# Re-layout of the FFN up-projection weight staging: three two-row staging pages per step, a four-block `w_up` host layout and a six-deep raw-page ring

A Trainium2 kernel in Tile, reviewed for correctness before it was run.

## The reference

~~~python
import jax, jax.numpy as jnp
from jax import lax
import numpy as np
D_MODEL = 1024
BATCH = 1
SEQ = 2048
DEPTH = 1
LRU_HEADS = 16
LRU_HEAD_DIM = 64
D_LRU = LRU_HEADS * LRU_HEAD_DIM
SC_GROUPS = 8
SC_GROUP_DIM = 64
D_SC = SC_GROUPS * SC_GROUP_DIM
D_MIX = D_LRU + D_SC
D_IN = 2 * D_LRU + 3 * D_SC
LRU_CONV_WIDTH = 4
SC_CONV_WIDTH = 3
RG_C = 8.0
D_FF = 3 * D_MODEL
FFN_CONV_WIDTH = 3
EPS = 1e-6
kernel_name = "hymba_style_rglru_shortconv_convffn"
def rms_norm(x, g):
    xf = x.astype(jnp.float32)
    y = xf * lax.rsqrt(jnp.mean(xf * xf, axis=-1, keepdims=True) + EPS)
    return (y * g.astype(jnp.float32)).astype(x.dtype)
def causal_dwconv(x, w):
    k_width = w.shape[0]
    s = x.shape[1]
    xp = jnp.pad(x, ((0, 0), (k_width - 1, 0), (0, 0)))
    y = xp[:, 0:s] * w[0]
    for k in range(1, k_width):
        y = y + xp[:, k:k + s] * w[k]
    return y
def rg_lru(x, wa, ba, wx, bx, lam):
    bsz, s, c = x.shape
    xh = x.reshape(bsz, s, LRU_HEADS, LRU_HEAD_DIM)
    r = jax.nn.sigmoid(jnp.einsum('bshi,hij->bshj', xh, wa).reshape(bsz, s, c) + ba)
    i = jax.nn.sigmoid(jnp.einsum('bshi,hij->bshj', xh, wx).reshape(bsz, s, c) + bx)
    log_a = -RG_C * r.astype(jnp.float32) * jax.nn.softplus(-lam.astype(jnp.float32))
    a = jnp.exp(log_a)
    mult = jnp.sqrt(-jnp.expm1(2.0 * log_a))
    b = mult * (i * x).astype(jnp.float32)
    def combine(left, right):
        a1, b1 = left
        a2, b2 = right
        return a1 * a2, a2 * b1 + b2
    _, h = lax.associative_scan(combine, (a, b), axis=1)
    return h.astype(x.dtype)
def setup_inputs(seed: int = 0) -> dict:
    key = jax.random.key(seed)
    ks = jax.random.split(key, 20)
    f32 = jnp.float32
    res_scale = (2.0 * DEPTH) ** -0.5
    x = jax.random.normal(ks[0], (BATCH, SEQ, D_MODEL), f32)
    norm1_g = 1.0 + 0.02 * jax.random.normal(ks[1], (DEPTH, D_MODEL), f32)
    w_in = jax.random.normal(ks[2], (DEPTH, D_MODEL, D_IN), f32) * D_MODEL ** -0.5
    lru_conv_w = jax.random.normal(ks[3], (DEPTH, LRU_CONV_WIDTH, D_LRU), f32) * LRU_CONV_WIDTH ** -0.5
    lru_conv_b = 0.02 * jax.random.normal(ks[4], (DEPTH, D_LRU), f32)
    lru_wa = jax.random.normal(ks[5], (DEPTH, LRU_HEADS, LRU_HEAD_DIM, LRU_HEAD_DIM), f32) * LRU_HEAD_DIM ** -0.5
    lru_ba = 0.02 * jax.random.normal(ks[6], (DEPTH, D_LRU), f32)
    lru_wx = jax.random.normal(ks[7], (DEPTH, LRU_HEADS, LRU_HEAD_DIM, LRU_HEAD_DIM), f32) * LRU_HEAD_DIM ** -0.5
    lru_bx = 0.02 * jax.random.normal(ks[8], (DEPTH, D_LRU), f32)
    u = jax.random.uniform(ks[9], (DEPTH, D_LRU), f32, minval=0.9, maxval=0.999)
    a0 = u ** (1.0 / RG_C)
    lru_lambda = jnp.log(a0) - jnp.log1p(-a0)
    sc_conv_w = jax.random.normal(ks[10], (DEPTH, SC_CONV_WIDTH, D_SC), f32) * SC_CONV_WIDTH ** -0.5
    w_out = jax.random.normal(ks[11], (DEPTH, D_MIX, D_MODEL), f32) * D_MIX ** -0.5 * res_scale
    norm2_g = 1.0 + 0.02 * jax.random.normal(ks[12], (DEPTH, D_MODEL), f32)
    w_up = jax.random.normal(ks[13], (DEPTH, D_MODEL, 2 * D_FF), f32) * D_MODEL ** -0.5
    ffn_conv_w = jax.random.normal(ks[14], (DEPTH, FFN_CONV_WIDTH, 2 * D_FF), f32) * FFN_CONV_WIDTH ** -0.5
    w_down = jax.random.normal(ks[15], (DEPTH, D_FF, D_MODEL), f32) * D_FF ** -0.5 * res_scale
    final_g = 1.0 + 0.02 * jax.random.normal(ks[16], (D_MODEL,), f32)
    return {"x": x, "norm1_g": norm1_g, "w_in": w_in, "lru_conv_w": lru_conv_w,
            "lru_conv_b": lru_conv_b, "lru_wa": lru_wa, "lru_ba": lru_ba, "lru_wx": lru_wx,
            "lru_bx": lru_bx, "lru_lambda": lru_lambda, "sc_conv_w": sc_conv_w, "w_out": w_out,
            "norm2_g": norm2_g, "w_up": w_up, "ffn_conv_w": ffn_conv_w, "w_down": w_down,
            "final_g": final_g}
def reference(x, norm1_g, w_in, lru_conv_w, lru_conv_b, lru_wa, lru_ba, lru_wx, lru_bx,
              lru_lambda, sc_conv_w, w_out, norm2_g, w_up, ffn_conv_w, w_down, final_g):
    splits = [D_LRU, 2 * D_LRU, 2 * D_LRU + D_SC, 2 * D_LRU + 2 * D_SC]
    for l in range(DEPTH):
        h = rms_norm(x, norm1_g[l])
        z = jnp.einsum('bsd,de->bse', h, w_in[l])
        lru_x, lru_gate, sc_b, sc_c, sc_x = jnp.split(z, splits, axis=-1)
        lru_x = causal_dwconv(lru_x, lru_conv_w[l]) + lru_conv_b[l]
        y_lru = rg_lru(lru_x, lru_wa[l], lru_ba[l], lru_wx[l], lru_bx[l], lru_lambda[l]) \
            * jax.nn.gelu(lru_gate)
        y_sc = sc_b * causal_dwconv(sc_c * sc_x, sc_conv_w[l])
        y_mix = jnp.concatenate([y_lru, y_sc], axis=-1)
        x = x + jnp.einsum('bse,ed->bsd', y_mix, w_out[l])
        h = rms_norm(x, norm2_g[l])
        u = causal_dwconv(jnp.einsum('bsd,df->bsf', h, w_up[l]), ffn_conv_w[l])
        gate, up = jnp.split(u, 2, axis=-1)
        x = x + jnp.einsum('bsf,fd->bsd', jax.nn.gelu(gate) * up, w_down[l])
    return rms_norm(x, final_g)
_drawn_inputs = setup_inputs
def setup_inputs(seed=0):
    import zlib
    import numpy as np
    out = dict(_drawn_inputs(seed))
    spreads = {}
    factors = {'norm1_g': 3.493,
     'lru_ba': 55.859,
     'lru_bx': 57.883,
     'norm2_g': 17.363,
     'final_g': 8.176,
     'lru_conv_b': 5.713}
    for name, (base, spread) in spreads.items():
        noise = np.random.default_rng([zlib.crc32(name.encode()), seed]).standard_normal(out[name].shape)
        drawn = base * np.exp(spread * noise) if base else spread * noise
        out[name] = __import__('jax').numpy.asarray(drawn.astype(out[name].dtype))
    for name, factor in factors.items():
        out[name] = (out[name] * factor).astype(out[name].dtype)
    return out
~~~

## The kernel before

This version passed the check below.

~~~python
from contextlib import ExitStack
import concourse.bass as bass
import concourse.tile as tile
from concourse import mybir
from concourse._compat import with_exitstack
F32 = mybir.dt.float32
F32R = mybir.dt.float32r
AF = mybir.ActivationFunctionType
ALU = mybir.AluOpType
P = 128
D = 1024
S = 2048
KC = D // P
T = 1024
NB = 512
NH = S // T
NLRU = 8
NSC = 4
NFF = 24
UNITS = [(u[0], int(u[1])) for u in "L0 L1 S0 L2 L3 S1 L4 L5 L6 L7 S2 S3".split()]
EPS = 1e-6
HP = 120
HALVES = (slice(0, P // 2), slice(P // 2, P))
HW = 90
HE = 30
WARM = 9
NOUT = NLRU + NSC
NI = NFF // 2
NO = NOUT // 2
W_OPS = ["W21", "W11", "W22", "W12"]
S_OPS = ["S1", "S2", "S3", "S4"]
F_OPS = ["B11", "B21", "B22", "T1", "T2", "T3", "T4"]
SWEEPS = [
    ("W11", "B11", True),
    ("S1", "T1", False),
    ("S2", "T2", True),
    ("W12", "B21", False),
    ("S3", "T3", True),
    ("S4", "B22", False),
    ("W22", "T4", True),
]
TAKEN = [
    [("11", 1, False)],
    [("12", 1, False), ("22", -1, False)],
    [("12", 1, False)],
    [("11", 1, True)],
    [("22", -1, True)],
    [("12", 1, True)],
    [("21", -1, True)],
]
PLACE = {"11": (0, 0), "12": (0, 1), "21": (1, 0), "22": (1, 1)}
SUMS = [("S1", "W21", "W22"), ("S3", "W21", "W11"), ("S2", "W11", "S1"), ("S4", "W12", "S2")]
O_G1, O_G2, O_GF = 0, 8, 16
O_LCW = 24
O_LCB = O_LCW + 32
O_BA = O_LCB + 8
O_BX = O_BA + 8
O_LAM = O_BX + 8
O_SCW = O_LAM + 8
O_FCW = O_SCW + 12
NPAR = O_FCW + 144
@with_exitstack
def block_kernel(
    ctx: ExitStack,
    tc: tile.TileContext,
    xT: bass.AP,
    w_in: bass.AP,
    w_gate: bass.AP,
    w_out: bass.AP,
    w_up: bass.AP,
    w_down: bass.AP,
    par: bass.AP,
    yT: bass.AP,
):
    nc = tc.nc
    ctx.enter_context(tc.manual_schedule(engines={mybir.EngineType.PE, mybir.EngineType.SP, mybir.EngineType.Pool}))
    cp = ctx.enter_context(tc.tile_pool(name="cp", bufs=1))
    sb = ctx.enter_context(tc.tile_pool(name="sb", bufs=1))
    ub = ctx.enter_context(tc.tile_pool(name="ub", bufs=1))
    dr = ctx.enter_context(tc.tile_pool(name="dr", bufs=1, space=bass.MemoryType.DRAM))
    pp = ctx.enter_context(tc.tile_pool(name="pp", bufs=8, space=bass.MemoryType.PSUM))
    g1 = cp.tile([P, KC], F32, name="g1")
    nc.scalar.dma_start(g1, par[:, :KC])
    prm = cp.tile([P, NPAR - KC], F32, name="prm")
    ones = cp.tile([P, P], F32, name="ones")
    nc.gpsimd.memset(ones, 1.0 / D)
    ones_r = cp.tile([P, P], F32R, name="ones_r")
    nc.scalar.activation(ones_r, ones, AF.Copy)
    eps = cp.tile([P, 1], F32, name="eps")
    nc.gpsimd.memset(eps, EPS)
    c8 = cp.tile([P, NLRU], F32, name="c8")
    nc8 = cp.tile([P, NLRU], F32, name="nc8")
    xl_halo = cp.tile([P, NLRU, 3], F32, name="xl_halo")
    dz = cp.tile([P, NLRU], F32, name="dz")
    mark = dz[:, 0:1]
    h_last = cp.tile([P, NLRU], F32, name="h_last")
    p_halo = cp.tile([P, NSC, 2], F32, name="p_halo")
    u_halo = cp.tile([P, 2 * NFF, 2], F32, name="u_halo")
    def blocks(name, ops, n):
        return {o: [dr.tile([P, 2, NB], F32, name=f"{name}_{o}_{k}") for k in range(n // 2)] for o in ops}
    y_d = [blocks(f"y_d{h}", F_OPS, NO) for h in range(NH)]
    f_d = [blocks(f"f_d{h}", F_OPS, NI) for h in range(NH)]
    so_d = blocks("so_d", S_OPS, NO)
    sd_d = blocks("sd_d", S_OPS, NI)
    x2_d = [[dr.tile([2, P, T], F32, name=f"x2_d{h}_{m}") for m in range(KC // 2)] for h in range(NH)]
    x3_d = [dr.tile([2, P, T], F32, name=f"x3_d{m}") for m in range(KC // 2)]
    def col(o):
        return g1[:, o : o + 1] if o < KC else prm[:, o - KC : o - KC + 1]
    def page(name, tag, bufs):
        return sb.tile([P, 2, NB], F32, name=name, tag=tag, bufs=bufs)
    def act(name):
        return page(name, "act", 28)
    def wpage(name):
        return page(name, "w", 10)
    def tmp(name):
        return page(name, "tmp", 7)
    def big(name, side):
        return ub.tile([P, T + 3], F32, name=name, tag="ab"[side], bufs=2)
    def raw_tile(name):
        return sb.tile([P, 3, NB], F32, name=name, tag="wr", bufs=4)
    def pst(name):
        return pp.tile([P, NB], F32, name=name, tag="ps")
    def pst2(name):
        return [pst(f"{name}_b{b}") for b in range(T // NB)]
    def flat(t):
        return t.rearrange("p a b -> p (a b)")
    def r32(ap):
        return ap.bitcast(F32R)
    def blk(b):
        return slice(b * NB, (b + 1) * NB)
    def decay_rates(z):
        t = cp.tile([P, NLRU], F32, name="dt")
        e = cp.tile([P, NLRU], F32, name="de")
        s2 = cp.tile([P, NLRU], F32, name="ds2")
        lam = prm[:, O_LAM - KC : O_LAM - KC + NLRU]
        nc.vector.tensor_scalar(z, lam, -1.0, None, ALU.mult)
        nc.vector.tensor_tensor(z, z, lam, ALU.max)
        nc.scalar.activation(t, z, AF.Tanh, scale=1.0 / 16.0)
        nc.vector.tensor_scalar(e, t, 1.0, None, ALU.add)
        nc.vector.reciprocal(e, e)
        nc.vector.tensor_scalar(t, t, -1.0, 1.0, ALU.mult, ALU.add)
        nc.vector.tensor_tensor(e, e, t, ALU.mult)
        for _ in range(3):
            nc.vector.tensor_tensor(e, e, e, ALU.mult)
        nc.vector.tensor_scalar(t, e, 2.0, None, ALU.add)
        nc.vector.reciprocal(t, t)
        nc.vector.tensor_tensor(t, t, e, ALU.mult)
        nc.vector.tensor_tensor(s2, t, t, ALU.mult)
        nc.vector.tensor_scalar(e, s2, 1.0 / 21.0, None, ALU.mult)
        for k in range(9, 0, -1):
            nc.vector.scalar_tensor_tensor(e, e, 1.0 / (2 * k + 1), s2, ALU.add, ALU.mult)
        nc.vector.scalar_tensor_tensor(e, e, 1.0, t, ALU.add, ALU.mult)
        nc.vector.tensor_scalar(t, lam, -1.0, 0.0, ALU.mult, ALU.max)
        nc.vector.scalar_tensor_tensor(t, e, 2.0, t, ALU.mult, ALU.add)
        nc.vector.tensor_scalar(c8, t, 8.0, None, ALU.mult)
        nc.vector.tensor_scalar(nc8, t, -8.0, None, ALU.mult)
    waiting = []
    pieces = []
    adds = []
    ready = []
    def defer(n, dst, src):
        waiting.append([n, dst, src])
    def tick():
        for w in waiting:
            w[0] -= 1
        due = [w for w in waiting if w[0] <= 0]
        waiting[:] = [w for w in waiting if w[0] > 0]
        for _, dst, src in due:
            nc.sync.dma_start(dst, src)
    def split(hi, lo, src):
        nc.scalar.activation(r32(hi), src, AF.Copy)
        nc.vector.tensor_tensor(r32(lo), src, hi, ALU.subtract)
    def mm3(ps, w, x, first, last):
        (whi, wlo), (xhi, xlo) = w, x
        for i, (a, b) in enumerate(((whi, xhi), (whi, xlo), (wlo, xhi))):
            nc.tensor.matmul(ps, r32(a), r32(b), start=(first and i == 0), stop=(last and i == 2))
    gate_w = []
    def load_gates():
        gate_w.append(flat(tmp("gw")).rearrange("p (c k) -> p c k", c=NLRU))
        nc.sync.dma_start(gate_w[0], w_gate.rearrange("c p k -> p c k"))
    def load_parts(src, name, parts, tile_=None):
        tile_ = raw_tile(f"wr_{name}") if tile_ is None else tile_
        raw = flat(tile_)[:, :T]
        hi = flat(wpage(f"wh_{name}"))
        lo = flat(wpage(f"wl_{name}"))
        n = T // parts
        for i in range(parts):
            ks = slice(i * n, (i + 1) * n)
            nc.sync.dma_start(raw[:, ks], src[:, ks])
            with tc.high_priority(offset=HW):
                split(hi[:, ks], lo[:, ks], raw[:, ks])
            yield hi, lo
    def load_weights(src, name):
        out = next(load_parts(src, name, 1))
        tick()
        return out
    def wcol(hl, k):
        s = slice(k * P, (k + 1) * P)
        return hl[0][:, s], hl[1][:, s]
    def product_step(ps, w, x, first, last):
        (whi, wlo), (xhi, xlo) = w, x
        for i, (a, b) in enumerate(((whi, xhi), (whi, xlo), (wlo, xhi))):
            for t in range(T // NB):
                nc.tensor.matmul(
                    ps[t], r32(a), r32(b[:, blk(t)]), start=(first and i == 0), stop=(last and i == 2)
                )
    def product(ps, wts, acts):
        n = len(acts)
        for k in range(n):
            product_step(ps, wcol(wts, k), acts[k], k == 0, k == n - 1)
    def add_square(acc, src, first, name, eng):
        if first:
            nc.scalar.activation(acc, src, AF.Square)
        else:
            sq = flat(tmp(f"sq_{name}"))[:, : src.shape[-1]]
            nc.scalar.activation(sq, src, AF.Square)
            eng.tensor_tensor(acc, acc, sq, ALU.add)
    def mean_split(acc, name):
        n = acc.shape[-1]
        hi = flat(tmp(f"rh_{name}"))[:, :n]
        lo = flat(tmp(f"rl_{name}"))[:, :n]
        with tc.high_priority(offset=HP):
            split(hi, lo, acc)
        return hi, lo
    def inv_rms(acc, name, parts=None):
        n = acc.shape[-1]
        terms = parts or mean_split(acc, name)
        pss = [pst(f"ms_{name}_{t}") for t in range(0, n, NB)]
        for i, x in enumerate(terms):
            for b, p in enumerate(pss):
                w, v = (ones_r, r32(x[:, blk(b)])) if i < 2 else (ones, x[:, blk(b)])
                nc.tensor.matmul(p, w, v, start=i == 0, stop=i == len(terms) - 1)
        with tc.high_priority(offset=HP):
            y = flat(tmp(f"ry_{name}"))[:, :n]
            for b, p in enumerate(pss):
                nc.scalar.activation(y[:, blk(b)], p, AF.Abs_reciprocal_sqrt, bias=eps)
                nc.vector.scalar_tensor_tensor(acc[:, blk(b)], p, EPS, y[:, blk(b)], ALU.add, ALU.mult)
            nc.vector.scalar_tensor_tensor(acc, acc, -0.5, y, ALU.mult, ALU.mult)
            nc.vector.scalar_tensor_tensor(acc, acc, 1.5, y, ALU.add, ALU.mult)
        return acc
    def with_halo(name, n, half, store, side, eng):
        t = big(name, side)
        if half == 0:
            eng.memset(t[:, 0:n], 0.0)
        else:
            eng.tensor_copy(t[:, 0:n], store)
        return t
    def keep_halo(t, n, half, store, eng):
        if half < NH - 1:
            eng.tensor_copy(store, t[:, T : T + n])
    def conv(dst, src, taps, o_w, bias=None):
        last = taps - 1
        if bias is None:
            nc.scalar.activation(dst, src[:, last : last + T], AF.Copy, scale=col(o_w + last))
        else:
            nc.scalar.activation(dst, src[:, last : last + T], AF.Identity, scale=col(o_w + last), bias=bias)
        for k in range(last - 1, -1, -1):
            nc.vector.scalar_tensor_tensor(dst, src[:, k : k + T], col(o_w + k), dst, ALU.mult, ALU.add)
    def lru_conv(c, half, ps, rs):
        xl = with_halo(f"xl{half}_{c}", 3, half, xl_halo[:, c, :], c % 2, nc.vector)
        evac(xl[:, 3 : 3 + T], ps, rs)
        keep_halo(xl, 3, half, xl_halo[:, c, :], nc.vector)
        cv = flat(act(f"cv{half}_{c}"))
        conv(cv, xl, 4, O_LCW + 4 * c, bias=col(O_LCB + c))
        return cv
    def lru_gate(c, half, ps, rs):
        g = flat(act(f"g{half}_{c}"))
        evac(g, ps, rs)
        return g
    def lru_gates(c, half, cv):
        pss = [pst2(f"z{name}{half}_{c}") for name in "ri"]
        for t in range(T // NB):
            for ps, rows in zip(pss, HALVES):
                nc.tensor.matmul(ps[t], gate_w[0][rows, c, :], cv[rows, blk(t)], start=True, stop=True)
        return pss
    def lru_scan(c, half, cv, g, *gates):
        n = f"{half}_{c}"
        r, i, a = (flat(act(f"{x}{n}")) for x in "ria")
        with tc.high_priority(offset=HP):
            for k, (rows, ps) in enumerate(zip(HALVES, gates)):
                for b, p in enumerate(ps):
                    for dst, o, at in ((r, O_BA, k), (i, O_BX, 1 - k)):
                        nc.scalar.activation(
                            dst[rows, blk(b)], p[HALVES[at], :], AF.Sigmoid, bias=col(o + c)[rows, :]
                        )
        nc.vector.tensor_tensor(i, i, cv, ALU.mult)
        m = cv
        nc.scalar.activation(a, r, AF.Exp, scale=nc8[:, c : c + 1])
        nc.scalar.activation(m, r, AF.Tanh, scale=c8[:, c : c + 1])
        nc.scalar.activation(r, a, AF.Square)
        nc.vector.scalar_tensor_tensor(m, r, 1.0, m, ALU.add, ALU.mult)
        nc.scalar.activation(m, m, AF.Sqrt)
        nc.vector.tensor_tensor(i, i, m, ALU.mult)
        h = r
        init = 0.0 if half == 0 else h_last[:, c : c + 1]
        nc.vector.tensor_tensor_scan(h, a, i, init, ALU.mult, ALU.add)
        if half < NH - 1:
            nc.vector.tensor_copy(h_last[:, c : c + 1], h[:, T - 1 : T])
        nc.scalar.activation(g, g, AF.Gelu_apprx_tanh)
        nc.vector.tensor_tensor(h, g, h, ALU.mult)
        return h
    def sum_step():
        if pieces:
            dst, src, add = pieces.pop(0)
            nc.sync.dma_start(dst, src)
            adds.append((dst, add))
        if len(adds) > 2 or adds and not pieces:
            nc.gpsimd.dma_start(*adds.pop(0), accum_op=ALU.add, max_dma_last_dim=2 * T)
    def in_product(o, half, acts):
        ps = pst2(f"zin{half}_{o}")
        wts = load_weights(w_in[o], f"in{half}_{o}")
        product(ps, wts, acts)
        if len(ready) > half:
            sum_step()
        return ps
    def evac(dst, ps, rs):
        with tc.high_priority(offset=HP):
            for b, p in enumerate(ps):
                nc.vector.tensor_tensor(dst[:, blk(b)], p, rs[:, blk(b)], ALU.mult)
    def sc_first(s, half, acts, rs, ps):
        cc = flat(act(f"cc{half}_{s}"))
        evac(cc, ps, rs)
        ps = in_product(24 + s, half, acts)
        pr = with_halo(f"pr{half}_{s}", 2, half, p_halo[:, s, :], 1, nc.vector)
        evac(pr[:, 2 : 2 + T], ps, rs)
        nc.vector.tensor_tensor(pr[:, 2 : 2 + T], pr[:, 2 : 2 + T], cc, ALU.mult)
        keep_halo(pr, 2, half, p_halo[:, s, :], nc.vector)
        return pr
    def sc_second(s, half, acts, rs, pr):
        ps = in_product(16 + s, half, acts)
        sbt = flat(act(f"sb{half}_{s}"))
        evac(sbt, ps, rs)
        cv = flat(act(f"sv{half}_{s}"))
        conv(cv, pr, 3, O_SCW + 3 * s)
        nc.vector.tensor_tensor(cv, cv, sbt, ALU.mult)
        return cv
    def x_prep(half, k, parts=1, beside=None):
        x = (flat(act(f"x{half}_{k}")) if half == 0 else big(f"x{half}_{k}", k % 2))[:, :T]
        hi = flat(act(f"xh{half}_{k}"))
        lo = flat(act(f"xl{half}_{k}"))
        g = col(O_G1 + k)
        n = T // parts
        for i in range(parts):
            ts = slice(i * n, (i + 1) * n)
            nc.sync.dma_start(x[:, ts], xT[k, :, half * T + i * n : half * T + (i + 1) * n])
            if beside is not None and i == 0:
                beside()
            nc.scalar.activation(r32(hi[:, ts]), x[:, ts], AF.Copy, scale=g)
            nc.vector.scalar_tensor_tensor(r32(lo[:, ts]), x[:, ts], g, hi[:, ts], ALU.mult, ALU.subtract)
        return hi, lo, x
    def x_square(half, k, acc, x):
        add_square(acc, x, k == 0, f"a{half}_{k}", nc.vector)
    def first_product(unit):
        kind, c = unit
        return c if kind == "L" else 20 + c
    def in_phase(half, acts, acc, between):
        if half == 0:
            acts = []
            raws = [raw_tile(f"wr_{half}_{i}") for i in range(3)]
            firsts = (0, NLRU, 1)
            loads = [
                load_parts(w_in[o], f"in{half}_{o}", KC // 2, tile_=t) for o, t in zip(firsts, raws)
            ]
            wts = [None, None, None]
            pss = [pst2(f"zin{half}_{o}") for o in firsts]
            xs = []
            for k in range(KC):
                def first_part():
                    wts[0] = next(loads[0])
                hi, lo, x = x_prep(half, k, 2 if k < 2 else 1, None if k else first_part)
                acts.append((hi, lo))
                xs.append(x)
                for i in range(1, 3) if k == 0 else range(2 if k in (1, 3, 5) else 0):
                    wts[i] = next(loads[i])
                for ps, wt in zip(pss[: 3 if k < 2 else 2], wts):
                    product_step(ps, wcol(wt, k), acts[k], k == 0, k == KC - 1)
                if k == 2:
                    nc.sync.dma_start(prm, par[:, KC:])
            for k in range(KC):
                x_square(half, k, acc, xs[k])
            for _ in loads[2]:
                pass
            load_gates()
        else:
            pss = [in_product(o, half, acts) for o in (0, NLRU)]
        parts = mean_split(acc, f"a{half}")
        rss = []
        def mean():
            rss.append(inv_rms(acc, f"a{half}", parts))
            nc.gpsimd.tensor_copy(mark, rss[0][:, 0:1])
            ready.append(True)
        if half == 0:
            mean()
            ps_2 = pss[2]
            for k in range(2, KC):
                product_step(ps_2, wcol(wts[2], k), acts[k], False, k == KC - 1)
            sum_step()
        else:
            ps_2 = None
            mean()
        rs = rss[0]
        cv = lru_conv(0, half, pss[0], rs)
        if half == 0:
            decay_rates(dz)
        cur = (cv, lru_gate(0, half, pss[1], rs))
        ps_n = None
        for n, (kind, c) in enumerate(UNITS):
            nxt = UNITS[n + 1] if n + 1 < len(UNITS) else None
            if kind == "L":
                if len(cur) < 2:
                    cur = (*cur, lru_gate(c, half, in_product(NLRU + c, half, acts), rs))
                cv, g = cur
                ps_n = ps_2 or in_product(first_product(nxt), half, acts)
                ps_2 = None
                ps_g = in_product(NLRU + nxt[1], half, acts) if n == 0 else None
                gates = lru_gates(c, half, cv)
                if nxt[0] == "L":
                    cur = (lru_conv(nxt[1], half, ps_n, rs),)
                    if ps_g is not None:
                        cur = (*cur, lru_gate(nxt[1], half, ps_g, rs))
                y = lru_scan(c, half, cv, g, *gates)
            else:
                pr = sc_first(c, half, acts, rs, ps_n)
                y = sc_second(c, half, acts, rs, pr)
                if nxt is not None:
                    ps_n = in_product(first_product(nxt), half, acts)
                    if nxt[0] == "L":
                        cur = (lru_conv(nxt[1], half, ps_n, rs),)
            last = n >= NOUT - 2
            if n % 2 == 0:
                even, yc = y, flat(tmp(f"yc{half}_{n}"))
                combine_even(y_d[half], 4 if last else 7, n // 2, even, yc)
            else:
                combine_odd(y_d[half], 8 if last else 7, n // 2, even, y, yc, flat(tmp(f"yd{half}_{n}")))
            between(n)
    def put(dst, when, i, op, src):
        defer(when, dst[op][i // 2][:, i % 2, :], src)
    def combine_even(dst, when, i, a, c):
        t0, t1 = blk(0), blk(1)
        put(dst, when, i, "B11", a[:, t0])
        nc.vector.tensor_tensor(c[:, t0], a[:, t0], a[:, t1], ALU.subtract)
        put(dst, when, i, "T1", c[:, t0])
    def combine_odd(dst, when, i, a, b, c, d):
        t0, t1 = blk(0), blk(1)
        nc.vector.tensor_tensor(d[:, t0], b[:, t1], a[:, t1], ALU.subtract)
        nc.vector.scalar_tensor_tensor(c[:, t1], c[:, t0], -1.0, b[:, t1], ALU.mult, ALU.subtract)
        nc.vector.scalar_tensor_tensor(d[:, t1], c[:, t1], -1.0, b[:, t0], ALU.mult, ALU.subtract)
        for op, src in zip(("T2", "B21", "T3", "B22", "T4"), (c[:, t1], b[:, t0], d[:, t0], b[:, t1], d[:, t1])):
            put(dst, when, i, op, src)
    def add_squares(acc, t, i, r, name):
        a = acc[:, blk(t)]
        sq = tmp(f"sq_{name}_{t}_{i}")
        nc.scalar.activation(flat(sq), flat(r), AF.Square)
        if i == 0:
            nc.vector.tensor_tensor(a, sq[:, 0, :], sq[:, 1, :], ALU.add)
        else:
            nc.vector.tensor_tensor(a, a, sq[:, 0, :], ALU.add)
            nc.vector.tensor_tensor(a, a, sq[:, 1, :], ALU.add)
    def res_page(name, side):
        return ub.tile([P, 2, NB], F32, name=name, tag="ab"[side], bufs=2)
    def x_residual(half, alloc):
        def get(key, p):
            mh, t = PLACE[key]
            r = alloc(key, f"xr{half}_{key}_{p}")
            c = 4 * mh + 2 * p
            o = half * T + t * NB
            nc.sync.dma_start(r, xT[c : c + 2, :, o : o + NB].rearrange("m p c -> p m c"))
            return r
        return get
    def store_pair(dst, t, r, when=1):
        defer(when, dst[:, :, blk(t)].rearrange("m p c -> p m c"), r)
    def h_prep(half, k, rs):
        a = big(f"ha{half}_{k}", 0)[:, :T]
        b = big(f"hb{half}_{k}", 0)[:, :T]
        for t, kk in ((a, k), (b, k + 4)):
            nc.sync.dma_start(t, x2_d[half][kk // 2][kk % 2])
            nc.vector.scalar_tensor_tensor(t, t, col(O_G2 + kk), rs, ALU.mult, ALU.mult)
        c = flat(tmp(f"hc{half}_{k}"))
        q = flat(tmp(f"hq{half}_{k}"))[:, :NB]
        t0, t1 = blk(0), blk(1)
        nc.vector.tensor_tensor(c[:, t0], a[:, t0], a[:, t1], ALU.subtract)
        nc.vector.scalar_tensor_tensor(c[:, t1], c[:, t0], -1.0, b[:, t1], ALU.mult, ALU.subtract)
        nc.vector.tensor_tensor(a[:, t1], b[:, t1], a[:, t1], ALU.subtract)
        nc.vector.scalar_tensor_tensor(q, c[:, t1], -1.0, b[:, t0], ALU.mult, ALU.subtract)
        out = {}
        for t, names in ((a, ("B11", "T3")), (b, ("B21", "B22")), (c, ("T1", "T2"))):
            hi, lo = act(f"hh{names[0]}{half}_{k}"), act(f"hl{names[0]}{half}_{k}")
            split(flat(hi), flat(lo), t)
            for i, n in enumerate(names):
                out[n] = (hi[:, i, :], lo[:, i, :])
        t4 = act(f"ht{half}_{k}")
        split(t4[:, 0, :], t4[:, 1, :], q)
        out["T4"] = (t4[:, 0, :], t4[:, 1, :])
        return out
    def up_weights(half, j):
        n = f"up{half}_{j}"
        one, other = raw_tile(f"wra_{n}"), raw_tile(f"wrb_{n}")
        for i, t in enumerate((one, other)):
            nc.sync.dma_start(t[:, 0:3:2, :], w_up[j, i].rearrange("p (h c) -> p h c", h=2))
        tick()
        at = {1: (one, 0), 4: (one, 1), 2: (one, 2), 3: (other, 0), 5: (other, 1), 0: (other, 2)}
        def part(o):
            t, i = at[o]
            return t[:, i, :]
        def two(lo_i, hi_i, name):
            t, a = at[lo_i]
            b = at[hi_i][1]
            src = t[:, a : b + 1 : b - a, :]
            hi, lo = wpage(f"wh{name}_{n}"), wpage(f"wl{name}_{n}")
            split(hi, lo, src)
            return [(hi[:, i, :], lo[:, i, :]) for i in range(2)]
        def add(o, a, b):
            nc.vector.tensor_tensor(part(o), part(a), part(b), ALU.add)
        add(4, 2, 0)
        w11, s1 = two(1, 4, "a")
        add(5, 4, 1)
        w12, s2 = two(3, 5, "b")
        add(1, 1, 0)
        s3, w22 = two(1, 2, "c")
        add(0, 5, 3)
        d = wpage(f"whd_{n}")
        split(d[:, 0, :], d[:, 1, :], part(0))
        return {"W11": w11, "W12": w12, "W22": w22, "S1": s1, "S2": s2, "S3": s3, "S4": (d[:, 0, :], d[:, 1, :])}
    class Pair:
        def __init__(self, half, j, hs, wt):
            self.half, self.j, self.hs, self.wt = half, j, hs, wt
            self.x, self.a, self.c = None, None, None
        def run(self, ps, w, x, first, last):
            hi, lo = self.wt[w]
            for k in range(4):
                s = slice(k * P, (k + 1) * P)
                f, l = first and k == 0, last and k == 3
                for i, (p, o) in enumerate(((hi, 0), (hi, 1), (lo, 0))):
                    nc.tensor.matmul(
                        ps,
                        r32(p[:, s]),
                        r32(self.hs[k][x][o]),
                        start=f and i == 0,
                        stop=l and i == 2,
                        skip_group_check=True,
                    )
        def copy(self, dst):
            with tc.high_priority(offset=HP):
                nc.scalar.activation(dst, self.x, AF.Copy)
        def add(self, dst, ps):
            with tc.high_priority(offset=HP):
                nc.vector.tensor_tensor(dst, ps, dst, ALU.add)
        def begin(self):
            n = f"{self.half}_{self.j}"
            self.ug = with_halo(f"ug{n}", 2, self.half, u_halo[:, self.j, :], 0, nc.gpsimd)
            self.un = with_halo(f"un{n}", 2, self.half, u_halo[:, NFF + self.j, :], 1, nc.gpsimd)
            self.g = [self.ug[:, 2 + b * NB : 2 + (b + 1) * NB] for b in range(2)]
            self.n = [self.un[:, 2 + b * NB : 2 + (b + 1) * NB] for b in range(2)]
            self.x = pst(f"zx{n}")
            self.run(self.x, "W11", "B11", True, False)
            self.copy(self.g[0])
        def sum1(self):
            self.c = pst(f"zc{self.half}_{self.j}")
            self.run(self.c, "S1", "T1", True, False)
        def second(self):
            a = pst(f"za{self.half}_{self.j}")
            self.run(a, "W12", "B21", True, True)
            self.add(self.g[0], a)
        def middle(self, between):
            self.run(self.x, "S2", "T2", False, False)
            self.copy(self.g[1])
            between()
            self.run(self.x, "S3", "T3", False, False)
            self.copy(self.n[1])
            self.add(self.n[1], self.c)
        def fourth(self):
            self.run(self.x, "W22", "T4", False, True)
            self.copy(self.n[0])
            keep_halo(self.un, 2, self.half, u_halo[:, NFF + self.j, :], nc.gpsimd)
        def end(self):
            self.run(self.c, "S4", "B22", False, True)
            self.add(self.g[1], self.c)
            keep_halo(self.ug, 2, self.half, u_halo[:, self.j, :], nc.gpsimd)
    even = []
    def up_rest(half, j, ug, un):
        cg, cu = flat(tmp(f"cg{half}_{j}")), flat(tmp(f"cu{half}_{j}"))
        conv(cu, un, 3, O_FCW + 3 * (NFF + j))
        conv(cg, ug, 3, O_FCW + 3 * j)
        nc.scalar.activation(cg, cg, AF.Gelu_apprx_tanh)
        nc.vector.scalar_tensor_tensor(cu, cg, -1.0, cu, ALU.mult, ALU.mult)
        when = {NFF - 2: 3, NFF - 1: 6}.get(j, 1)
        if j % 2 == 0:
            combine_even(f_d[half], when, j // 2, cu, cg)
            even.append((cu, cg))
        else:
            a, c = even.pop()
            combine_odd(f_d[half], when, j // 2, a, cu, c, cg)
    def up_phase(half, hs, between):
        wts = [up_weights(half, 0), up_weights(half, 1)]
        cur = Pair(half, 0, hs, wts[0])
        cur.begin()
        cur.sum1()
        for j in range(NFF):
            if j + 2 < NFF:
                wts.append(up_weights(half, j + 2))
            nxt = Pair(half, j + 1, hs, wts[j + 1]) if j + 1 < NFF else None
            if nxt is None:
                cur.middle(cur.sum1)
                cur.second()
                cur.fourth()
            else:
                cur.middle(cur.second)
                nxt.begin()
                cur.fourth()
                if j + 2 < NFF:
                    nxt.sum1()
            cur.end()
            up_rest(half, j, cur.ug, cur.un)
            cur = nxt
            between(j)
    def sums(src, dst, n):
        for o, a, b in SUMS:
            for i2 in range(n // 2):
                t = flat(dst[o][i2])
                add = src[W_OPS.index(b), i2] if b in W_OPS else flat(dst[b][i2])
                pieces.append((t, src[W_OPS.index(a), i2], add))
    def sweeps(half, wsrc, fsrc, ni, name, residual, done, beside, tail=0):
        res = {}
        fetch = {}
        for key, at in (("11", ((0, 1), (0, 2))), ("22", ((1, 0), (1, 0))), ("12", ((1, 1), (1, 2))), ("21", ((6, 1), (6, 1)))):
            for p, a in enumerate(at):
                fetch.setdefault(a, []).append((key, p))
        step = 0
        for s, (wo, fo, on_x) in enumerate(SWEEPS):
            if s == 0:
                xs = [pst(f"{name}x{half}_{m}") for m in range(4)]
            ps = xs if on_x else [pst(f"{name}y{half}_{s}_{m}") for m in range(4)]
            first, last = s == 0 or not on_x, s == len(SWEEPS) - 1
            held = []
            def mm(ms, wt, ft, i, k):
                for m in ms:
                    c = slice(m * P, (m + 1) * P)
                    w = (wt[0][:, k, c], wt[1][:, k, c])
                    for n, (p, x) in enumerate(((w[0], ft[0]), (w[0], ft[1]), (w[1], ft[0]))):
                        nc.tensor.matmul(
                            ps[m],
                            r32(p),
                            r32(x[:, k, :]),
                            start=first and i == 0 and n == 0,
                            stop=(last or not on_x) and i == ni - 1 and n == 2,
                            skip_group_check=True,
                        )
            for i2 in range(ni // 2):
                raws = []
                for n, src in (("w", wsrc(wo, i2)), ("f", fsrc[fo][i2])):
                    raws.append(raw_tile(f"wr{n}_{name}{half}_{s}_{i2}")[:, 0:2, :])
                    nc.sync.dma_start(raws[-1], src)
                tick()
                parts = []
                with tc.high_priority(offset=HW):
                    for raw, n in zip(raws, "wf"):
                        home = act if tail and last and i2 >= ni // 2 - 2 else wpage
                        hi, lo = home(f"{n}h_{name}{half}_{s}_{i2}"), home(f"{n}l_{name}{half}_{s}_{i2}")
                        split(hi, lo, raw)
                        parts.append((hi, lo))
                for key, p in fetch.get((s, i2), ()):
                    res.setdefault(key, []).append(residual(key, p))
                for k in range(2):
                    if last and 2 * i2 + k >= ni - tail:
                        held.append((*parts, 2 * i2 + k, k))
                    else:
                        mm(range(4), *parts, 2 * i2 + k, k)
                beside(step)
                step += 1
            for m in range(4):
                for h in held:
                    mm((m,), *h)
                for key, sign, final in TAKEN[s]:
                    r = res[key][m // 2][:, m % 2, :]
                    with tc.high_priority(offset=HE if not last else 2 * HP if m == 3 else HP):
                        nc.vector.tensor_tensor(r, r, ps[m], ALU.add if sign > 0 else ALU.subtract)
                    if final:
                        done(key, m, res[key][m // 2])
    def nothing(_):
        pass
    warm = pst("warm")
    for i in range(WARM):
        nc.tensor.matmul(warm[:, :P], ones, ones, start=True, stop=True)
    def acc_tile(name):
        return flat(tmp(f"ss_{name}"))
    ss1 = [None, None]
    ss2 = [None, None]
    ss1[0] = acc_tile("a0")
    sums(w_out, so_d, NO)
    in_phase(0, None, ss1[0], nothing)
    sums(w_down, sd_d, NI)
    x1 = []
    ss1[1] = acc_tile("a1")
    ss2[0] = acc_tile("b0")
    def x1_beside(s):
        if s % 2 == 0 and 2 <= s <= 2 * KC:
            hi, lo, x = x_prep(1, len(x1))
            x_square(1, len(x1), ss1[1], x)
            x1.append((hi, lo))
    def wsrc(w, sums):
        def get(o, i2):
            if o in W_OPS:
                return w[W_OPS.index(o), i2].rearrange("p (k c) -> p k c", k=2)
            return sums[o][i2]
        return get
    def store_done(dst, acc, name):
        def done(key, m, r):
            if m % 2 == 0:
                return
            mh, t = PLACE[key]
            store_pair(dst[2 * mh + m // 2], t, r, 2 if key == "21" else 4)
            add_squares(acc, t, 0 if key in ("11", "22") and m == 1 else 1, r, f"{name}{key}{m}")
        return done
    out_w = wsrc(w_out, so_d)
    sweeps(
        0,
        out_w,
        y_d[0],
        NO,
        "o",
        x_residual(0, lambda key, n: act(n)),
        store_done(x2_d[0], ss2[0], "b0"),
        x1_beside,
    )
    rs2 = [[], []]
    def late_mean(acc, name, out, first):
        held = []
        def between(n):
            if n == first:
                held.append(mean_split(acc, name))
            elif n == first + 1:
                out.append(inv_rms(acc, name, held[0]))
        return between
    hs = [[], []]
    mean0 = late_mean(ss2[0], "b0", rs2[0], 1)
    def beside_mixers(n):
        mean0(n)
        if n == NOUT - 2:
            hs[0].append(h_prep(0, 0, rs2[0][0]))
    in_phase(
        1,
        x1,
        ss1[1],
        beside_mixers,
    )
    ss2[1] = acc_tile("b1")
    def h_beside(half, at):
        def beside(s):
            if s in at:
                hs[half].append(h_prep(half, len(hs[half]), rs2[half][0]))
        return beside
    def res_alloc(key, n):
        return res_page(n, 1) if key == "12" else tmp(n) if key == "21" else act(n)
    sweeps(
        1,
        out_w,
        y_d[1],
        NO,
        "o",
        x_residual(1, res_alloc),
        store_done(x2_d[1], ss2[1], "b1"),
        h_beside(0, (3, 8, 14)),
    )
    up_phase(0, hs[0], late_mean(ss2[1], "b1", rs2[1], 1))
    ss3 = acc_tile("c0")
    down_w = wsrc(w_down, sd_d)
    def down_residual(half, alloc):
        def get(key, p):
            mh, t = PLACE[key]
            r = alloc(key, f"x2r{half}_{key}_{p}")
            nc.sync.dma_start(r, x2_d[half][2 * mh + p][:, :, blk(t)].rearrange("m p c -> p m c"))
            return r
        return get
    sweeps(
        0,
        down_w,
        f_d[0],
        NI,
        "d",
        down_residual(0, lambda key, n: res_page(n, "21 12".split().index(key)) if key in ("21", "12") else act(n)),
        store_done(x3_d, ss3, "c0"),
        h_beside(1, (4, 12, 25, 34)),
    )
    rs3 = []
    up_phase(1, hs[1], late_mean(ss3, "c0", rs3, 1))
    def scaled(ap, m, rs):
        nc.vector.scalar_tensor_tensor(ap, ap, col(O_GF + m), rs, ALU.mult, ALU.mult)
    accl = [flat(tmp(f"ss_l{t}"))[:, :NB] for t in range(2)]
    kept = {}
    terms = []
    def down1_beside(s):
        if s >= 4 and s % 4 == 0 and s // 4 <= KC // 2:
            i = s // 4 - 1
            for m in range(2):
                t = act(f"fx{i}_{m}")
                nc.sync.dma_start(flat(t), x3_d[i][m])
                scaled(flat(t), 2 * i + m, rs3[0])
                defer(4, yT[2 * i + m, :, 0:T], flat(t))
        if s == 6 * (NI // 2) + 1:
            finish_block(1, inv_rms(accl[1], "l1"))
    def finish_block(t, rs):
        for key in ("12", "22") if t else ("11", "21"):
            mh = PLACE[key][0]
            for p, r in enumerate(kept[key]):
                for m in range(2):
                    c = 4 * mh + 2 * p + m
                    scaled(r[:, m, :], c, rs)
                    defer(4, yT[c, :, T + t * NB : T + (t + 1) * NB], r[:, m, :])
    def down1_done(key, m, r):
        t = PLACE[key][1]
        if m % 2 == 0:
            kept.setdefault(key, []).append(r)
        with tc.high_priority(offset=HP if key == "21" else 0):
            if key == "21" and m >= 2:
                sq = flat(tmp(f"sq_last{m}"))[:, :NB]
                nc.scalar.activation(sq, r[:, m % 2, :], AF.Square)
                terms.append(sq)
                return
            add_square(accl[t], r[:, m % 2, :], key in ("11", "22") and m == 0, f"l{key}_{m}", nc.vector)
            if key == "21" and m == 1:
                terms.extend(mean_split(accl[0], "l0"))
    sweeps(1, down_w, f_d[1], NI, "d", down_residual(1, lambda key, n: act(n)), down1_done, down1_beside, tail=4)
    finish_block(0, inv_rms(accl[0], "l0", terms))
    while waiting:
        tick()
def _cols(a):
    import numpy as np
    a = np.asarray(a)
    return a.reshape(-1, P).T
def _taps(a):
    import numpy as np
    a = np.asarray(a)
    k, c = a.shape
    return a.reshape(k, c // P, P).transpose(2, 1, 0).reshape(P, -1)
def _blocks(w, n):
    import numpy as np
    w = w.reshape(n // 2, 2, 2, P, 2, NB)
    at = ((1, 0), (0, 0), (1, 1), (0, 1))
    return np.stack([w[:, :, kh, :, mh].transpose(0, 2, 1, 3).reshape(n // 2, P, T) for mh, kh in at])
def _arrange(i):
    import numpy as np
    f = {k: np.asarray(v) for k, v in i.items()}
    x = f["x"]
    out = {}
    out["xT"] = x[0].T.reshape(KC, P, S)
    out["w_in"] = f["w_in"][0].reshape(KC, P, 28, P).transpose(2, 1, 0, 3).reshape(28, P, D)
    w = [f[name][0].reshape(NLRU, 2, 64, 64) for name in ("lru_wa", "lru_wx")]
    out["w_gate"] = np.concatenate(
        [np.concatenate([w[k][:, k], w[1 - k][:, k]], axis=2) for k in range(2)], axis=1
    )
    w = f["w_out"][0].reshape(NOUT, P, D)
    out["w_out"] = _blocks(w[[c if kind == "L" else NLRU + c for kind, c in UNITS]], NO)
    out["w_down"] = _blocks(f["w_down"][0], NI)
    w = f["w_up"][0].reshape(2, KC // 2, P, 2, NFF, P).transpose(4, 3, 0, 2, 1, 5).reshape(NFF, 2, 2, P, NB)
    out["w_up"] = np.stack([np.concatenate([w[:, 0, h], w[:, 1, 1 - h]], axis=2) for h in range(2)], axis=1)
    out["par"] = np.concatenate(
        [
            _cols(f["norm1_g"][0]),
            _cols(f["norm2_g"][0]),
            _cols(f["final_g"]),
            _taps(f["lru_conv_w"][0]),
            _cols(f["lru_conv_b"][0]),
            _cols(f["lru_ba"][0]),
            _cols(f["lru_bx"][0]),
            _cols(f["lru_lambda"][0]),
            _taps(f["sc_conv_w"][0]),
            _taps(f["ffn_conv_w"][0]),
        ],
        axis=1,
    )
    return {k: np.ascontiguousarray(v) for k, v in out.items()}
_INS = ["xT", "w_in", "w_gate", "w_out", "w_up", "w_down", "par"]
def kernel(**inputs):
    import numpy as np
    import concourse.bacc as bacc
    from concourse.bass_utils import run_bass_kernel_spmd
    nc = bacc.Bacc("TRN2", target_bir_lowering=False, num_devices=1, dynamic_dma_scratch_size=1024)
    arranged = _arrange(inputs)
    arrays, args = {}, []
    for name in _INS:
        a = arranged[name]
        arrays[f"in_{name}"] = a
        args.append(nc.dram_tensor(f"in_{name}", a.shape, mybir.dt.from_np(a.dtype), kind="ExternalInput").ap())
    args.append(nc.dram_tensor("out_yT", (KC, P, S), F32, kind="ExternalOutput").ap())
    with tile.TileContext(nc) as tc:
        block_kernel(tc, *args)
    r = run_bass_kernel_spmd(nc, [arrays], core_ids=[0])
    y = r.results[0]["out_yT"]
    return np.ascontiguousarray(y.reshape(D, S).T).reshape(1, S, D)
~~~

## The change

The raw weight staging ring changes from four three-row tiles to six two-row pages of the same total size. The mixer products and the sweeps, which only ever used two rows, then get a deeper prefetch. For the up projection, the host stores the four blocks W11, W12, W22 and W21 separately. Each step loads them into three pages so that W11/S1, W12/S2 and W22/S3 lie side by side, forms the Strassen-style weight sums in the free rows, and splits each whole page into high and low float32r parts.

~~~diff
--- before.py
+++ after.py
@@ -116,9 +116,9 @@
         return page(name, "tmp", 7)
     def big(name, side):
         return ub.tile([P, T + 3], F32, name=name, tag="ab"[side], bufs=2)
     def raw_tile(name):
-        return sb.tile([P, 3, NB], F32, name=name, tag="wr", bufs=4)
+        return page(name, "wr", 6)
     def pst(name):
         return pp.tile([P, NB], F32, name=name, tag="ps")
     def pst2(name):
         return [pst(f"{name}_b{b}") for b in range(T // NB)]
@@ -493,35 +493,31 @@
         out["T4"] = (t4[:, 0, :], t4[:, 1, :])
         return out
     def up_weights(half, j):
         n = f"up{half}_{j}"
-        one, other = raw_tile(f"wra_{n}"), raw_tile(f"wrb_{n}")
-        for i, t in enumerate((one, other)):
-            nc.sync.dma_start(t[:, 0:3:2, :], w_up[j, i].rearrange("p (h c) -> p h c", h=2))
+        ta, tb, tcd = (raw_tile(f"wr{k}_{n}") for k in "abc")
+        nc.sync.dma_start(ta[:, 0, :], w_up[j, 0])
+        nc.sync.dma_start(tcd, w_up[j, 2:4].rearrange("h p c -> p h c"))
+        nc.sync.dma_start(tb[:, 0, :], w_up[j, 1])
         tick()
-        at = {1: (one, 0), 4: (one, 1), 2: (one, 2), 3: (other, 0), 5: (other, 1), 0: (other, 2)}
-        def part(o):
-            t, i = at[o]
-            return t[:, i, :]
-        def two(lo_i, hi_i, name):
-            t, a = at[lo_i]
-            b = at[hi_i][1]
-            src = t[:, a : b + 1 : b - a, :]
+        def two(src, name):
             hi, lo = wpage(f"wh{name}_{n}"), wpage(f"wl{name}_{n}")
             split(hi, lo, src)
             return [(hi[:, i, :], lo[:, i, :]) for i in range(2)]
-        def add(o, a, b):
-            nc.vector.tensor_tensor(part(o), part(a), part(b), ALU.add)
-        add(4, 2, 0)
-        w11, s1 = two(1, 4, "a")
-        add(5, 4, 1)
-        w12, s2 = two(3, 5, "b")
-        add(1, 1, 0)
-        s3, w22 = two(1, 2, "c")
-        add(0, 5, 3)
+        def add(dst, a, b):
+            nc.vector.tensor_tensor(dst, a, b, ALU.add)
+        w11, w12, w22, w21 = ta[:, 0, :], tb[:, 0, :], tcd[:, 0, :], tcd[:, 1, :]
+        s1, s2, s3, s4 = ta[:, 1, :], tb[:, 1, :], tcd[:, 1, :], ta[:, 1, :]
+        add(s1, w22, w21)
+        add(s2, s1, w11)
+        add(s3, w11, w21)
+        p11, p1 = two(ta, "a")
+        p12, p2 = two(tb, "b")
+        p22, p3 = two(tcd, "c")
+        add(s4, s2, w12)
         d = wpage(f"whd_{n}")
-        split(d[:, 0, :], d[:, 1, :], part(0))
-        return {"W11": w11, "W12": w12, "W22": w22, "S1": s1, "S2": s2, "S3": s3, "S4": (d[:, 0, :], d[:, 1, :])}
+        split(d[:, 0, :], d[:, 1, :], s4)
+        return {"W11": p11, "W12": p12, "W22": p22, "S1": p1, "S2": p2, "S3": p3, "S4": (d[:, 0, :], d[:, 1, :])}
     class Pair:
         def __init__(self, half, j, hs, wt):
             self.half, self.j, self.hs, self.wt = half, j, hs, wt
             self.x, self.a, self.c = None, None, None
@@ -647,9 +643,9 @@
                         )
             for i2 in range(ni // 2):
                 raws = []
                 for n, src in (("w", wsrc(wo, i2)), ("f", fsrc[fo][i2])):
-                    raws.append(raw_tile(f"wr{n}_{name}{half}_{s}_{i2}")[:, 0:2, :])
+                    raws.append(raw_tile(f"wr{n}_{name}{half}_{s}_{i2}"))
                     nc.sync.dma_start(raws[-1], src)
                 tick()
                 parts = []
                 with tc.high_priority(offset=HW):
@@ -851,9 +847,9 @@
     w = f["w_out"][0].reshape(NOUT, P, D)
     out["w_out"] = _blocks(w[[c if kind == "L" else NLRU + c for kind, c in UNITS]], NO)
     out["w_down"] = _blocks(f["w_down"][0], NI)
     w = f["w_up"][0].reshape(2, KC // 2, P, 2, NFF, P).transpose(4, 3, 0, 2, 1, 5).reshape(NFF, 2, 2, P, NB)
-    out["w_up"] = np.stack([np.concatenate([w[:, 0, h], w[:, 1, 1 - h]], axis=2) for h in range(2)], axis=1)
+    out["w_up"] = np.stack([w[:, mh, kh] for mh, kh in ((0, 0), (0, 1), (1, 1), (1, 0))], axis=1)
     out["par"] = np.concatenate(
         [
             _cols(f["norm1_g"][0]),
             _cols(f["norm2_g"][0]),
~~~

## The check

The check is the build for the chip, then a run in the instruction-level simulator with its race detector on. The run must end, and the outputs must be finite and agree with the reference within bounds. The ways it can end:

A. it passes
B. a data race: two accesses to the same memory (SBUF, PSUM or DRAM) that nothing orders, a PSUM bank conflict among them
C. a semaphore race: a wait that different increments can meet, or an increment or clear that is not ordered with a wait and can change what the wait sees
D. deadlock or hang: instructions wait on each other for ever, whether the build finds the cycle, the simulator stops, or the run times out
E. NaN or inf turns up in an output or on the way
F. wrong values: finite, but they differ from the reference by more than the check allows
G. a read of memory that was never written or still holds another tile's data, or an access out of bounds
H. the build refuses the kernel: no space, an operand or instruction that the hardware rules do not allow, or a check of the builder such as low-precision accumulation
I. the chip stops the program with an error

## The review, before the run

**SBUF space.** The old ring was 4 × 3 × 2 KiB = 24 KiB per partition. `page(name, "wr", 6)` is 6 × 2 × 2 KiB = 24 KiB. The pools sum to roughly 223 KiB, so there is little room, but the total does not move.

**Host layout.** `w[:, mh, kh]` has shape (24, 128, 512). Stacking on axis 1 gives (24, 4, 128, 512) in the order W11, W12, W22, W21. The loads put index 0 in `ta[:, 0]`, index 1 in `tb[:, 0]`, and `w_up[j, 2:4]` in `tcd` as W22, W21. The unpacking `w22, w21 = tcd[:, 0, :], tcd[:, 1, :]` agrees, and so does the (mh, kh) convention in `_blocks`.

**Sums against `SUMS`.**
- S1 = W22+W21.
- S2 = S1+W11.
- S3 = W11+W21, in place over W21. S1 has already read W21, and nothing needs it later.
- S4 = S2+W12, written over S1 in `ta[:, 1]`. `add(s4, ...)` follows `two(ta, "a")`, and the write-after-read on that row is tracked.

`two(tcd, "c")` returns (W22, S3), unpacked as `p22, p3`. The old code had (S3, W22), and the unpacking changed with it. The dictionary keys are right.

**Uninitialised reads.** Each page is split whole. Both rows of `ta` and `tb` are written by one DMA and one add, and both rows of `tcd` by one DMA. `load_parts` takes `flat(tile_)[:, :T]`, which is now exactly the page. Sweeps use `raw_tile(...)` whole, and their sources are [P, 2, NB]. No third row is used anywhere.

**Slot order.** The first writes come in the order `ta`, `tcd`, `tb`, while `tile()` calls come in the order a, b, c. Slots go by first write. `up_rest` already creates `cg` before `cu` and writes `cu` first.

**Deadlock.** Each step takes three of six slots, where it took two of four.
- The SP loads for step j+2 need all three pages of step j. The last is `ta`, held until the S4 split into `whd`. Previously `other` was held until that same split.
- The `w` pages keep their count (7 per step, 10 slots) and their grouping: W11/S1, W12/S2, W22/S3, S4. `whd` of step j needs the page ten earlier, `wlb` of step j-1, which frees after `second` and the S2 run of iteration j-1. PE reaches those before anything needs step j+2.
- In sweeps each step uses two raws of six, so SP waits less than before.
- At the start of `up_phase`, two calls fill all six slots, as two calls filled all four. The last sweep splits free them without depending on later SP work.
- At the end, sweep steps reuse the pages of calls 22 and 23, which again wait only on earlier splits and adds.

**Deferred stores.** There is still one `tick()` per `up_weights` call and one per sweep step, so `f_d` stores precede their reads on SP as before.

**Least trusted place.** `add(s2, s1, w11)` writes `tb[:, 1, :]` but reads only `ta`, so no data dependence puts it behind the DMA into `tb[:, 0, :]`. In the old code the first sum read both pages, which ordered every later write behind both loads. Here DVE could reach `tb` while SP still waits for its slot.

The add therefore needs its own wait on the previous occupant's release. Tile supplies allocation and release dependences for accesses to a tile. The passing version already relies on this: `with_halo` writes `ug[:, 0:2]` on Pool while `copy(self.g[0])` writes a disjoint part on ACT without reading Pool's bytes.

The similar case of `add(s1, ...)` writing `ta[:, 1]` is covered anyway. It waits for the `tcd` load, which SP issues after `ta`'s slot wait. The DMA rows and DVE rows are disjoint 2 KiB ranges.

**Engine rules and numerics.** All DVE operands start at partition 0. The in-place S3 uses identical access patterns for input and output. The `r32` splits are unchanged, so the float32r operands are produced as before. PSUM use and matmul flags are untouched.

Chances: A 90, B 3, C 1, D 3, E 0, F 1, G 1, H 1, I 0.

Forecast: A.

## The result

The version passed the check. It also gave the right result on a Trainium2 chip.

## Which parts matter

Each of these was run through the same check:

- the change without its part at lines 120 to 120 (from `return sb.tile([P, 3, NB], F32, name=name, tag="wr", bufs=4)`) of the kernel before: was refused by the build ("AssertionError: in_.size() = 131072, out.size() = 196608 in_.shape = (128, 2, 512), out.shape = (128, 3, 512) /   line 882, in kernel: block_kernel(tc, *args) /   line 711, in block_kernel: sweeps(")

## Why

**Shapes: the one place a run decides.** The new `raw_tile` returns `page(name, "wr", 6)`, a [128, 2, 512] tile. The sweeps now load it whole with `nc.sync.dma_start(raws[-1], src)`, without the old `[:, 0:2, :]`. With the three-row tile kept and the rest of the change in place, the build refused a transfer called from `sweeps`: "in_.shape = (128, 2, 512), out.shape = (128, 3, 512)". The unsliced loads therefore need the two-row tile; the old `[:, 0:2, :]` would fit either tile. In code order `in_phase(0, ...)` comes before any sweep and would still have built, because it cuts with `flat(tile_)[:, :T]`. The reverse slip, the new page with the old `t[:, 0:3:2, :]`, would ask for a third row that the page does not have (not run).

**Space.** The ring goes from 4 × 6 KiB to 6 × 4 KiB, 24 KiB per partition both times. A seventh page would add 4 KiB to pools that sum to about 223 KiB. The Trainium skill's SBUF page gives 224 KiB active, so the build should run out of room (not run).

**Layout and values.** The host stacks `((0, 0), (0, 1), (1, 1), (1, 0))`, that is W11, W12, W22, W21. The loads send index 0 to `ta`, 1 to `tb` and 2:4 to `tcd`. The four sums keep the operands and order of the old code: W22+W21, then +W11; W11+W21; and S2+W12. The values should therefore be the same as before. Swapping the last two host pairs, or leaving `p22, p3` in the old order, would give finite wrong values (not run).

**Two rows are written over.**
- S3 replaces W21 in `tcd[:, 1, :]`. `add(s1, w22, w21)` has already read W21, and no later line reads it.
- S4 replaces S1 in `ta[:, 1, :]`. `add(s4, s2, w12)` stands after `two(ta, "a")`, so both readers of that split precede it in code, and Tile tracks the write after those reads.

Moving the S4 add above that split would make the S1 weights equal S4 (not run).

**Ring reuse.** The holder is step j. Its splits and adds in `up_weights(half, j)` stand earlier in code and release its three pages, `ta` last at the `whd` split. The waiter is the SP load in the call for step j+2, later in code.

The `whd` split itself needs the `w` page ten back, `wlb` of step j-1. That page is freed by the S2 and W12 runs in iteration j-1. Those matmuls use weights loaded before step j+2's, so on this chain nothing the holder needs stands behind the waiter. The old code had the same chain with two tiles of four. The build and the run both finished.

**The S2 write into `tb`.** `add(s2, s1, w11)` reads only `ta` and writes `tb[:, 1, :]`, so no data ties it to the load of `tb[:, 0, :]`. It must not write before the slot's earlier tile is released. Tile derives that from the accesses to the tile, and the race detector found nothing. The passing kernel before has the same shape in `Pair.begin`: `with_halo` writes two columns on Pool while ACT and DVE fill the others.

**Not settled.** No run isolates the `tb` ordering, the S4 position, the host order or the ring depth. Whether a ring of four or five two-row pages would also pass is not run.

## On a chip

The version also gave the right result on a Trainium2 chip, but nothing shown tells how often it was run there. Dependent DVE steps that stand next to each other, such as S1 and S2, need ordering on silicon although they share an engine: the Trainium skill's VectorE page measured stale same-engine reads where no semaphore stood between two consecutive operations, so that step rests on the wait that Tile emits.

## The review in hindsight

The forecast of A was right. The most useful step was to single out `add(s2, s1, w11)` as a write with no data dependence on the `tb` load, and to close it with Tile's release dependences and the `with_halo` pattern of the passing version.

That precedent is slightly weaker than the review makes it. The ACT copy in `begin` also waits for matmuls, so it has less chance to run early, while the data of the S2 add come from other loads and one sum.

The shape check was sound. "`load_parts` takes `flat(tile_)[:, :T]`" and "Sweeps use `raw_tile(...)` whole" separate the two kinds of user, and the run without the ring change failed in the other kind, the sweeps. The slot count against the old two-of-four case was also carried through correctly.

## What to carry to other kernels

When a shared staging tile changes shape, list every user and check whether each one slices it or takes it whole; here a mixture of old tile and new loads was refused by the build on a size mismatch. When a step goes from fewer large tiles to more small ones, recount bytes per partition and slots per step against the ring. Look too for writes that have lost the data dependence that used to put them behind a load, and find what else orders them.
